# Two-layer hybrid stack of gated FFNs, S5 scan mixer and gMLP mixer

A Trainium2 kernel in Tile, and a series of changes to it. Each change is traced through the code, then its result is given.

The kernel runs six sublayers over 256 tokens held as two 128-token tiles `h[0]` and `h[1]`: four gated FFNs, one S5 mixer and one gMLP mixer. `Stream` loads weights by DMA in blocks of 2048 columns and splits each into a float32r `hi` and a remainder `lo`, with at most `N_SPLIT` blocks split and not yet done. Every split matmul is three TensorE passes into a PSUM accumulator, with the activations transposed and split into `xt` or, inside the FFN, into `gts` tiles. `close` runs a sublayer's last output blocks, adds the residual, normalises and transposes for the next sublayer. Preparation for a mixer sits in `ws.background`, one item per tick, and Tile orders engines by the tiles they read and write.

## The inputs

The reference program's inputs, by name, type and shape:

~~~text
x: float32 [1, 256, 1024]
ln_g: float32 [2, 3, 1024]
ln_b: float32 [2, 3, 1024]
ffn_w_in: float32 [2, 2, 1024, 5632]
ffn_w_out: float32 [2, 2, 2816, 1024]
s5_w_in: float32 [1, 1024, 1024]
s5_a_re: float32 [1, 64, 64]
s5_a_im: float32 [1, 64, 64]
s5_log_dt: float32 [1, 64]
s5_b_re: float32 [1, 64, 64, 16]
s5_b_im: float32 [1, 64, 64, 16]
s5_c_re: float32 [1, 64, 16, 64]
s5_c_im: float32 [1, 64, 16, 64]
s5_d: float32 [1, 1024]
s5_w_glu: float32 [1, 1024, 1024]
s5_b_glu: float32 [1, 1024]
s5_w_out: float32 [1, 1024, 1024]
g_w_in: float32 [1, 1024, 2048]
g_b_in: float32 [1, 2048]
g_ln_g: float32 [1, 1024]
g_ln_b: float32 [1, 1024]
g_w_s: float32 [1, 8, 128, 128]
g_b_s: float32 [1, 8, 128]
g_w_out: float32 [1, 1024, 1024]
~~~

## The kernel

This version passes the check below. Parts that the changes do not touch are left out, as marked.

~~~python
import math
from contextlib import ExitStack
import concourse.bass as bass
import concourse.tile as tile
from concourse import mybir
from concourse.masks import make_identity
from concourse._compat import with_exitstack
F32 = mybir.dt.float32
F32R = mybir.dt.float32r
I32 = mybir.dt.int32
AF = mybir.ActivationFunctionType
ALU = mybir.AluOpType
PSUM = bass.MemoryType.PSUM
P = 128
D = 1024
KD = D // P
SEQ = 256
DFF = 2816
FC = 256
NCH = DFF // FC
ALPHA = math.sqrt(2.0)
EPS = 1e-5
HEADS = 8
PAIRS = 32
CT = 8
T = 4
NS = SEQ // T
TWO_PI = (6.28125, 0.0019350051879882812, 3.019916050561733e-07)
LN2 = (0.693359375, -2.12194440e-4)
ROUND = 1.5 * 2.0 ** 23
SUB = 2048
SUBS = (("ffn", 0, 0), ("s5", 0, 1), ("ffn", 0, 2), ("ffn", 1, 0), ("gmlp", 1, 1), ("ffn", 1, 2))
N_SPLIT = 5
N_RAW = 3
N_Q = 6
N_SMALL = 18
class Stream:
    def __init__(self, nc, raw_pool, split_pool):
        self.nc, self.raw_pool, self.split_pool = nc, raw_pool, split_pool
        self.specs, self.raws, self.parts = [], {}, {}
        self.n_loaded = self.n_split = self.n_done = 0
        self.background = []
        self.limit = None
    def add(self, *parts):
        self.specs.append(parts)
        return len(self.specs) - 1
    def load(self):
        i = self.n_loaded
        raw = self.raw_pool.tile([P, SUB], F32, tag="raw", name=f"raw{i}")
        for dst, src in self.specs[i]:
            self.nc.sync.dma_start(out=dst(raw), in_=src)
        self.raws[i] = raw
        self.n_loaded += 1
    def next_block(self):
        i = self.n_split
        if i == self.n_loaded:
            self.load()
        raw = self.raws.pop(i)
        hi = self.split_pool.tile([P, SUB], F32R, tag="hi", name=f"hi{i}")
        lo = self.split_pool.tile([P, SUB], F32R, tag="lo", name=f"lo{i}")
        self.parts[i] = (hi, lo)
        self.n_split += 1
        return raw, hi, lo
    def split(self, pieces=1, eng=None):
        nc = self.nc
        eng = eng or [nc.vector]
        raw, hi, lo = self.next_block()
        w = SUB // pieces
        for p in range(pieces):
            s = slice(p * w, (p + 1) * w)
            nc.scalar.copy(hi[:, s], raw[:, s])
            eng[p % len(eng)].tensor_tensor(lo[:, s], raw[:, s], hi[:, s].bitcast(F32), op=ALU.subtract)
    def split_slowly(self):
        nc = self.nc
        raw, hi, lo = self.next_block()
        nc.scalar.copy(hi, raw)
        def rest(s):
            nc.vector.tensor_tensor(lo[:, s], raw[:, s], hi[:, s].bitcast(F32), op=ALU.subtract)
        return [lambda s=slice(p, p + SUB // 2): rest(s) for p in (0, SUB // 2)]
    def fill(self):
        end = len(self.specs) if self.limit is None else self.limit
        while self.n_loaded < end and self.n_loaded - self.n_split < N_RAW:
            self.load()
    def tick(self, n=1, pieces=1, eng=None):
        while n and self.n_split < len(self.specs) and self.n_split - self.n_done < N_SPLIT:
            self.split(pieces, eng)
            self.fill()
            n -= 1
        if self.background:
            self.background.pop(0)()
    def get(self, i):
        while self.n_split <= i:
            assert self.n_split - self.n_done < N_SPLIT
            self.tick()
        return self.parts[i]
    def done(self, i):
        self.parts.pop(i)
        self.n_done += 1
@with_exitstack
def hybrid(ctx: ExitStack, tc: tile.TileContext, a: dict, out: bass.AP, subs=SUBS):
    nc = tc.nc
    pool = lambda name, bufs, **kw: ctx.enter_context(tc.tile_pool(name=name, bufs=bufs, **kw))
# ... lines 103 to 112 left out
    ident = const.tile([P, P], F32, name="ident")
    make_identity(nc, ident)
    zero = const.tile([P, P], F32R, name="zero")
    nc.gpsimd.memset(zero.bitcast(F32), 0.0)
    mhalf = const.tile([P, 1], F32, name="mhalf")
    nc.gpsimd.memset(mhalf, -0.5)
    h = [const.tile([P, D], F32, name=f"h{t}") for t in range(2)]
    xt = xt_p.tile([P, 2, 2, KD, P], F32R, name="xt")
    xth, xtl = ([xt[:, t, j] for t in range(2)] for j in range(2))
    ws = Stream(nc, raw_p, split_p)
    def transpose_split(src, hi, lo, n, perm=False):
        ps = mm_p.tile([P, 512], F32, tag="mm", name="tps")
        for j in range(n):
            nc.tensor.transpose(ps[:, j * P:(j + 1) * P], src[:, j * P:(j + 1) * P], ident)
        v = ps[:, :n * P].rearrange("p (n t) -> p n t", n=n)
        if perm:
            v = v.rearrange("p n (k t) -> p n t k", t=T)
            hi, lo = (x.rearrange("p n (t k) -> p n t k", t=T) for x in (hi, lo))
        nc.scalar.copy(hi, v)
        nc.vector.tensor_tensor(lo, v, hi.bitcast(F32), op=ALU.subtract)
    def make_xt(t, perm=False):
        for g in range(2):
            s = slice(4 * g, 4 * g + 4)
            transpose_split(h[t][:, 512 * g:512 * g + 512], xth[t][:, s], xtl[t][:, s], 4, perm)
    def mm3(ps, xh, xl, wh, wl, start, stop):
        nc.tensor.matmul(ps, xh, wh, start=start, stop=False)
        nc.tensor.matmul(ps, xh, wl, start=False, stop=False)
        nc.tensor.matmul(ps, xl, wh, start=False, stop=stop)
    def mm3t(ps, wh, wl, k, start, stop):
        xh, xl = (xt[:, :, j, k] for j in range(2))
        nc.tensor.matmul(ps, wh, xh, start=start, stop=False)
        nc.tensor.matmul(ps, wh, xl, start=False, stop=False)
        nc.tensor.matmul(ps, wl, xh, start=False, stop=stop)
    def load_ln(li, si, eng):
        g = ln_p.tile([P, D], F32, tag="gam", name="gam")
        b = ln_p.tile([P, D], F32, tag="bet", name="bet")
        eng.dma_start(out=g, in_=a["ln_g"][li, si:si + 1, :].broadcast_to([P, D]))
        eng.dma_start(out=b, in_=a["ln_b"][li, si:si + 1, :].broadcast_to([P, D]))
        return g, b
    def rstd_of(mv, eps):
        rstd = st_p.tile([P, 2], F32, tag="rstd", name="rstd")
        nc.gpsimd.tensor_scalar(rstd[:, 0:1], mv[:, 1:2], eps, 1.0, op0=ALU.add, op1=ALU.mult)
        nc.gpsimd.tensor_tensor(rstd[:, 1:2], rstd[:, 0:1], mhalf, op=ALU.pow)
        return rstd[:, 1:2]
    def normalize(dst, src, mv, rstd, g, b):
        for n in range(2):
            s = slice(512 * n, 512 * n + 512)
            nc.vector.scalar_tensor_tensor(src[:, s], in0=src[:, s], scalar=mv[:, 0:1], in1=g[:, s], op0=ALU.subtract, op1=ALU.mult)
        for n in range(2):
            s = slice(512 * n, 512 * n + 512)
            nc.vector.scalar_tensor_tensor(dst[:, s], in0=src[:, s], scalar=rstd, in1=b[:, s], op0=ALU.mult, op1=ALU.add)
    def layernorm(t, acc, gb, hscale, eps):
        r = ln_p.tile([P, D], F32, tag="r", name="r", bufs=2)
        st = st_p.tile([P, 2, 6], F32, tag="bst", name="bst")
        for n in range(2):
            s = slice(512 * n, 512 * n + 512)
            nc.vector.scalar_tensor_tensor(r[:, s], in0=h[t][:, s], scalar=hscale, in1=acc[n], op0=ALU.mult, op1=ALU.add)
            nc.vector.bn_stats(st[:, n], r[:, s])
        mv = st_p.tile([P, 2], F32, tag="mv", name="mv")
        nc.vector.bn_aggr(mv, st)
        normalize(h[t], r, mv, rstd_of(mv, eps), *gb)
    def add_cols(w, col, width):
        ids = []
        for kh in range(2):
            src = w[512 * kh:512 * kh + 512, col:col + width].rearrange("(k p) n -> p k n", p=P)
            ids.append(ws.add((lambda raw: raw.rearrange("p (k n) -> p k n", k=4), src)))
        return ids
    def add_rows(w, row):
        src = w[row:row + 256, :].rearrange("(k p) n -> p k n", p=P)
        return ws.add((lambda raw: raw.rearrange("p (k n) -> p k n", k=2), src))
    def in_mm(ids, t, ps, ks):
        for k in ks:
            wh, wl = ws.get(ids[k // 4])
            s = slice(512 * (k % 4), 512 * (k % 4) + 512)
            mm3(ps, xth[t][:, k], xtl[t][:, k], wh[:, s], wl[:, s], k == 0, k == KD - 1)
    def done(ids):
        for i in ids:
            ws.done(i)
    def new_acc():
        return [acc_p.tile([P, 512], F32, tag="acc", name="acc") for _ in range(2)]
    def close(li, si, acc, blocks, mm, before, hscale, eps, first, last):
        gb = load_ln(li, si, nc.sync if first else nc.gpsimd)
        for t in range(2):
            for j, b in enumerate(blocks):
                before(t, j)
                for n, kt in [(0, 0), (0, 1), (1, 0), (1, 1)]:
                    mm(j, t, n, kt, acc[t][n])
                if t == 1:
                    ws.done(b)
                    if j == 0:
                        ws.tick()
                elif j < len(blocks) - 1:
                    ws.tick()
            if t == 1 and not last:
                make_xt(0, next_kind[li, si] == "s5")
                ws.tick(1, 2, [nc.gpsimd, nc.vector])
            layernorm(t, acc[t], gb, hscale, eps)
            if last:
                for n in range(2):
                    s = slice(512 * n, 512 * n + 512)
                    (nc.sync, nc.scalar)[n].dma_start(out=out[0, P * t:P * t + P, s], in_=h[t][:, s])
    def plan_ffn(li, fi, fine):
        w_in, w_out = a["ffn_w_in"][li, fi], a["ffn_w_out"][li, fi]
        ids = {"in": {}, "out": {}}
        def add_in(c):
            ids["in"][c] = []
            for kh in range(2):
                parts = []
                step = 2 if fine and c == 0 else 4
                for k in range(0, 4, step):
                    for g in range(2):
                        col = g * DFF + c * FC
                        row = 512 * kh + P * k
                        src = w_in[row:row + P * step, col:col + FC].rearrange("(k p) n -> p k n", p=P)
                        dst = lambda raw, g=g, k=k, step=step: raw.rearrange("p (k g n) -> p k g n", k=4, g=2)[:, k:k + step, g, :]
                        parts.append((dst, src))
                ids["in"][c].append(ws.add(*parts))
        add_in(0)
        add_in(1)
# ... lines 232 to 237 left out
    def ffn(ids, li, si, first, last):
# ... lines 239 to 241 left out
        def new_gt(c, m):
            if (c, m) not in gts:
                gts[c, m] = gt_p.tile([P, 2, SEQ], F32R, tag="gt", name="gt")
            return gts[c, m]
        def finish_g():
            while pend:
                c, t, g = pend.pop(0)
                ps = mm_p.tile([P, 2, P], F32, tag="mm", name="tps")
                for m in range(2):
                    nc.tensor.transpose(ps[:, m], g[:, m * P:(m + 1) * P], ident)
                for m in range(2):
                    hi, lo = (new_gt(c, m)[:, j, P * t:P * t + P] for j in range(2))
                    nc.scalar.copy(hi, ps[:, m])
                    nc.vector.tensor_tensor(lo, ps[:, m], hi.bitcast(F32), op=ALU.subtract)
        def in_act(c, t, ps):
            sgg = g_p.tile([P, 2, FC], F32, tag="sgg", name="sgg")
            sg, g = sgg[:, 0], sgg[:, 1]
            nc.scalar.activation(sg, ps[:, :FC], AF.Silu)
            nc.vector.tensor_tensor(g, ps[:, FC:], sg, op=ALU.mult)
            pend.append((c, t, g))
        def step_in(c, t):
            ps = mm_p.tile([P, 512], F32, tag="mm", name="ips")
# ... lines 264 to 272 left out
        def chunk_in(c):
            for m in range(2):
                ps = mm_p.tile([P, 2, SEQ], F32, tag="mm", name="ips")
# ... lines 276 to 287 left out
        def act_t(c, m, ps):
            sgg = g_p.tile([P, 2, SEQ], F32, tag="sgg", name="sgg")
            sg, g = sgg[:, 0], sgg[:, 1]
            x = new_gt(c, m)
            nc.scalar.activation(sg, ps[:, 0], AF.Silu)
            nc.vector.tensor_tensor(g, ps[:, 1], sg, op=ALU.mult)
            nc.scalar.copy(x[:, 0], g)
            nc.vector.tensor_tensor(x[:, 1], g, x[:, 0].bitcast(F32), op=ALU.subtract)
        def start_in():
            i = ids["in"][0]
            ps = [mm_p.tile([P, 512], F32, tag="mm", name="ips") for _ in range(2)]
# ... lines 299 to 309 left out
            done(i)
        def mm_out(c, t, n, kt, ps):
            gh, gl = (gts[c, kt][:, j, P * t:P * t + P] for j in range(2))
            wh, wl = ws.get(ids["out"][c])
            s = slice(D * kt + 512 * n, D * kt + 512 * n + 512)
            mm3(ps, gh, gl, wh[:, s], wl[:, s], c == 0 and kt == 0, c == NCH - 1 and kt == 1)
        def step_out(c, t):
            if c == 0:
                acc[t] = new_acc()
            for kt in range(2):
                for n in range(2):
                    mm_out(c, t, n, kt, acc[t][n])
            if t == 1:
                ws.done(ids["out"][c])
            ws.tick()
        if first:
            start_in()
            chunk_in(1)
        else:
            step_in(0, 0)
            step_in(1, 0)
# ... lines 331 to 334 left out
            chunk_in(c)
            if c < NCH - 1:
                step_out(c - 2, 0)
                step_out(c - 2, 1)
        c0 = NCH - 3
        close(li, si, acc, [ids["out"][c] for c in range(c0, NCH)], lambda j, t, n, kt, ps: mm_out(c0 + j, t, n, kt, ps),
              lambda t, j: None, 2 * ALPHA, 4 * EPS, first, last)
    def close_mixer(ids, li, si, before, hscale, eps, first, last):
        def mm(j, t, n, kt, ps):
            wh, wl = ws.get(ids[j])
            k = 2 * j + kt
            s = slice(D * kt + 512 * n, D * kt + 512 * n + 512)
            mm3(ps, xth[t][:, k], xtl[t][:, k], wh[:, s], wl[:, s], k == 0, k == KD - 1)
        close(li, si, [new_acc(), new_acc()], ids, mm, before, hscale, eps, first, last)
    def plan_gmlp():
        cols = [add_cols(a["g_w_in"][0], c, 512) for c in (1024, 1536, 0, 512)]
        return cols, [add_rows(a["g_w_out"][0], 256 * b) for b in range(4)]
    def load_gmlp(pool):
        row = lambda ap: ap.broadcast_to([P, ap.shape[-1]])
        b_v = pool.tile([P, D], F32, name="b_v")
        nc.gpsimd.dma_start(out=b_v, in_=row(a["g_b_in"][0:1, D:2 * D]))
        vg = pool.tile([P, D], F32, name="vg")
        nc.gpsimd.dma_start(out=vg, in_=row(a["g_ln_g"][0:1, :]))
        vb = pool.tile([P, D], F32, name="vb")
        nc.gpsimd.dma_start(out=vb, in_=row(a["g_ln_b"][0:1, :]))
        b_u = load_column(pool, a["g_b_in"][0, 0:D], "b_u")
        b_s = pool.tile([P, HEADS, P], F32, name="b_s")
        nc.gpsimd.dma_start(out=b_s.rearrange("p h i -> p (h i)"), in_=row(a["g_b_s"].rearrange("o h i -> o (h i)")))
        w_s = pool.tile([P, HEADS, P], F32, name="w_s")
        nc.gpsimd.dma_start(out=w_s, in_=a["g_w_s"][0].rearrange("h i j -> i h j"))
        w_st = pool.tile([P, HEADS, P], F32, name="w_st")
        return b_v, vg, vb, b_u, b_s, w_s, w_st
    def prepare_gmlp(par):
        w_s, w_st = par[5:]
        for q in range(2):
            ps = mm_p.tile([P, 512], F32, tag="mm", name="wps")
            for j in range(4):
                nc.tensor.transpose(ps[:, j * P:(j + 1) * P], w_s[:, 4 * q + j], ident)
            nc.scalar.copy(w_st[:, 4 * q:4 * q + 4], ps.rearrange("p (h i) -> p h i", h=4))
        nc.gpsimd.memset(w_st[64:128, :, 0:64], 0.0)
    def gmlp(plan, par, pool, li, si, first, last):
        cols, rows = plan
        b_v, vg, vb, b_u, b_s, _, w_st = par
        v = [pool.tile([P, D], F32, name=f"v{t}") for t in range(2)]
        u = [pool.tile([P, SEQ], F32, name=f"u{h}") for h in range(HEADS)]
        def step_v(c, t):
            ps = mm_p.tile([P, 512], F32, tag="mm", name="zps")
            in_mm(cols[c], t, ps, range(4))
            ws.tick()
            in_mm(cols[c], t, ps, range(4, KD))
            z = v[t][:, 512 * c:512 * c + 512]
            nc.vector.tensor_tensor(z, ps, b_v[:, 512 * c:512 * c + 512], op=ALU.add)
            nc.scalar.activation(z, z, AF.Gelu_apprx_tanh)
            if t == 1:
                done(cols[c])
            ws.tick()
        def step_u(hd):
            ids = cols[2 + hd // 4]
            ps = mm_p.tile([P, SEQ], F32, tag="mm", name="zps")
            for k in range(KD):
                wh, wl = ws.get(ids[k // 4])
                s = slice(512 * (k % 4) + P * (hd % 4), 512 * (k % 4) + P * (hd % 4) + P)
                mm3t(ps, wh[:, s], wl[:, s], k, k == 0, k == KD - 1)
            nc.scalar.activation(u[hd], ps, AF.Gelu_apprx_tanh, bias=b_u[:, hd:hd + 1])
            if hd % 4 == 3:
                done(ids)
            ws.tick()
        def norm_v(t):
            st = st_p.tile([P, 2, 6], F32, tag="bst", name="bst")
            for n in range(2):
                nc.vector.bn_stats(st[:, n], v[t][:, 512 * n:512 * n + 512])
            mv = st_p.tile([P, 2], F32, tag="mv", name="mv")
            nc.vector.bn_aggr(mv, st)
            normalize(v[t], v[t], mv, rstd_of(mv, EPS), vg, vb)
        def spatial(hd):
            ps = mm_p.tile([P, 2, 2, P], F32, tag="mm", name="sps")
            for j in range(2):
                for t in range(2):
                    nc.tensor.matmul(ps[:, j, t], v[t][:, (hd + j) * P:(hd + j + 1) * P], w_st[:, hd + j], start=True, stop=True)
            for j in range(2):
                us = u[hd + j].rearrange("p (t i) -> p t i", t=2)
                x = g_p.tile([P, 2, P], F32, tag="sgg", name="x")
                nc.vector.tensor_tensor(x, ps[:, j], b_s[:, hd + j].unsqueeze(1).broadcast_to([P, 2, P]), op=ALU.add)
                nc.vector.tensor_tensor(us, us, x, op=ALU.mult)
        def split_g(hd):
            us = u[hd].rearrange("p (t i) -> p t i", t=2)
            nc.scalar.copy(xt[:, :, 0, hd], us)
            nc.vector.tensor_tensor(xt[:, :, 1, hd], us, xt[:, :, 0, hd].bitcast(F32), op=ALU.subtract)
        step_v(0, 0)
        step_v(1, 0)
        make_xt(1)
        norm_v(0)
        step_v(0, 1)
        step_v(1, 1)
        norm_v(1)
        for hd in range(HEADS):
            step_u(hd)
            if hd >= 4 and hd % 2:
                spatial(hd - 5)
        spatial(4)
        for hd in range(4):
            split_g(hd)
        spatial(6)
        def before(t, j):
            if t == 0 and j in (1, 2):
                for hd in (2 * j + 2, 2 * j + 3):
                    split_g(hd)
        close_mixer(rows, li, si, before, ALPHA, EPS, first, last)
    def load_column(pool, src, name):
        t = pool.tile([P, CT], F32, name=name)
        with nc.allow_non_contiguous_dma(reason="1024 values, transposed"):
            nc.sync.dma_start(out=t, in_=src.rearrange("(j p) -> p j", p=P))
        return t
    def plan_s5():
        cols = [add_cols(a["s5_w_in"][0], c, 512) for c in (0, 512)]
        glu = [add_rows(a["s5_w_glu"][0], 256 * b) for b in range(4)]
        return cols, glu, [add_rows(a["s5_w_out"][0], 256 * b) for b in range(4)]
    def prepare_s5(sm, qp, dram):
        V, G = nc.vector, nc.gpsimd
        MUL, ADD, SUB = ALU.mult, ALU.add, ALU.subtract
        small = lambda name: sm.tile([P, PAIRS], F32, tag="sm", name=name, bufs=N_SMALL)
        big = lambda name, shape: qp.tile(shape, F32, tag="q", name=name)
        over = lambda x, n: x.unsqueeze(len(x.shape)).broadcast_to([*x.shape, n])
        def tt(e, o, x, y, op):
            e.tensor_tensor(o, x, y, op=op)
            return o
        def ts(e, o, x, s1, op0, s2, op1):
            e.tensor_scalar(o, x, s1, s2, op0=op0, op1=op1)
            return o
        load = nc.sync.dma_start
        m4 = sm.tile([P, PAIRS], F32, name="m4")
        val, zs = {}, []
        res = {"m4": m4, "rows": dram.tile([CT, P, 2, 4, P], F32, name="rows"), "tc": dram.tile([CT, P, D], F32, name="tc")}
        def loads():
            val["raw"] = sm.tile([PAIRS, 2, P], F32, tag="s5t", name="s5a")
            for j, nm in enumerate(("s5_a_re", "s5_a_im")):
                load(out=val["raw"][:, j], in_=a[nm][0].rearrange("(q g) p -> q (g p)", g=2))
            val["ldt"] = small("ldt")
# ... lines 473 to 497 left out
        def exp_end(name):
            for e in val["e"]:
                V.tensor_scalar(e.bitcast(I32), e.bitcast(I32), 23, None, op0=ALU.logical_shift_left)
                tt(G, val[name], val[name], e, MUL)
        def turn_a():
            ps = mm_p.tile([P, 512], F32, tag="mm", name="aps")
            for j in range(2):
                nc.tensor.transpose(ps[:, PAIRS * j:PAIRS * j + PAIRS], val["raw"][:, j], ident[:PAIRS, :PAIRS])
            for j, nm in enumerate(("ar", "ai")):
                val[nm] = small(nm)
                nc.scalar.copy(val[nm], ps[:, PAIRS * j:PAIRS * j + PAIRS])
            exp(val["ldt"], "dt")
        def angle():
            exp_end("dt")
            th, n, x = tt(G, small("th"), val["ai"], val["dt"], MUL), small("n"), small("x")
            ts(G, n, th, 1.0 / (2.0 * math.pi), MUL, ROUND, ADD)
            ts(G, n, n, -ROUND, ADD, 1.0, MUL)
            for part in TWO_PI:
                ts(G, x, n, -part, MUL, 0.0, ADD)
                tt(G, th, th, x, ADD)
            ts(G, th, th, 3.1415925, ALU.min, -3.1415925, ALU.max)
            val["th"] = th
        def magnitude():
            exp(tt(G, small("adr"), val["ar"], val["dt"], MUL), "mag")
        def sines():
            cs, sn = small("cs"), small("sn")
            nc.scalar.activation(cs, val["th"], AF.Sin, scale=0.5)
            nc.scalar.activation(sn, val["th"], AF.Sin)
            val["cs"], val["sn"] = cs, sn
            exp_end("mag")
# ... lines 528 to 566 left out
        def spread():
            cq = val["fac"][:, T:].rearrange("p a b c -> p (a b c)").rearrange("p (r j s) -> p r j s", r=2, s=4)
            for t in range(T):
                for sq in range(4):
                    G.tensor_copy(cq[32 * t:32 * t + 32, :, :, sq], val["cf"][t][32 * sq:32 * sq + 32])
            val["cq"] = cq
# ... lines 573 to 587 left out
        def grow(x, level, z):
            L = 1 << level
            zc, zn = (over(v, L) for v in z)
            c, s = (x[:, j, :, 0:L] for j in range(2))
            oc, os = (x[:, j, :, L:2 * L] for j in range(2))
            if "tmp" not in val:
                val["tmp"] = sm.tile([P, 256], F32, tag="s5t", name="s5t")
            t = val["tmp"][:, 0:z[0].shape[1] * L].rearrange("p (q k) -> p q k", k=L)
            tt(G, oc, c, zc, MUL)
            tt(G, t, s, zn, MUL)
            tt(G, oc, oc, t, SUB)
            tt(G, os, c, zn, MUL)
            tt(G, t, s, zc, MUL)
            tt(G, os, os, t, ADD)
        def base_table(level):
            if level == 0:
                val["base"] = ln_p.tile([P, 2, PAIRS, 16], F32, tag="gam", name="base")
                G.memset(val["base"][:, 0, :, 0:1], 1.0)
                G.memset(val["base"][:, 1, :, 0:1], 0.0)
            grow(val["base"], level, zs[level + 1])
        def table(ct, level):
            q = slice(4 * ct, 4 * ct + 4)
            if level == 4:
                val["tb"] = gt_p.tile([P, 2, 4, NS], F32, tag="gt", name="tb")
                for j in range(2):
                    G.tensor_copy(val["tb"][:, j, :, 0:16], val["base"][:, j, q])
            grow(val["tb"], level, [z[:, q] for z in zs[level + 1]])
            if level == 5:
                G.dma_start(out=res["tc"][ct, :, 0:512], in_=val["tb"].rearrange("p j q k -> p (j q k)"))
        def load_b(j):
            nm = ("s5_b_re", "s5_b_im")[j]
            bq = val["bq", j] = qp.tile([P, PAIRS, 4, 16], F32, tag="c", name=f"bq{j}", bufs=2)
            src = a[nm][0].rearrange("(q g) (b p) c -> g b p q c", g=2, b=2)
            for sq in range(4):
                load(out=bq[0:32, :, sq], in_=src[sq // 2, sq % 2])
        def copy_b(j, n):
            nc.scalar.copy(val["bq", j][n:2 * n], val["bq", j][0:n])
        def b_rows(j, part):
            if "s" not in val:
                val["s"] = ln_p.tile([P, 8, 4, 2, 16], F32, tag="bet", name="s")
                V.memset(val["s"], 0.0)
            h = slice(8 * part, 8 * part + 8)
            prod = big("prod", [P, 2, 8, 4, 16])
            for i in range(2):
                tt(V, prod[:, i], val["bq", i][:, h], over(val["cq"][:, i ^ j, h], 16), MUL)
            for g in range(2):
                x = slice(2 * g, 2 * g + 2)
                tt(V, val["s"][:, :, x, g], prod[:, 0, :, x], prod[:, 1, :, x], (SUB, ADD)[j])
        def b_turn(j, part):
            w = big("w", [P, 8, P])
            V.transpose(w.rearrange("p j s -> p (j s)"), val["s"].rearrange("p j s g c -> p (j s g c)"))
            load(out=res["rows"][2 * part:2 * part + 2, :, j].rearrange("t p q s -> p t q s"),
                 in_=w.rearrange("p (t q) s -> p t q s", t=2))
        def b_load():
            b = val["b"] = big("b", [P, 2, PAIRS, 16])
            for j, nm in enumerate(("s5_b_re", "s5_b_im")):
                load(out=b[:, j], in_=a[nm][0].rearrange("(q g) p c -> (g p) q c", g=2))
            val["bar"] = [ln_p.tile([P, PAIRS, 2, 16], F32, tag="r", name=f"bar{j}", bufs=2) for j in range(2)]
            for x in val["bar"]:
                G.memset(x, 0.0)
        def b_bar(j):
            prod = big("prod", [P, 2, PAIRS, 16])
            for i in range(2):
                tt(V, prod[:, i], val["b"][:, i], over(val["cf"][T - 1][:, i ^ j], 16), MUL)
            for g in range(2):
                s = slice(64 * g, 64 * g + 64)
                tt(V, val["bar"][j][s, :, g], prod[s, 0], prod[s, 1], (SUB, ADD)[j])
        def c_load(j):
            cz = val["cz", j] = big(f"cz{j}", [P, PAIRS, 32])
            V.memset(cz, 0.0)
            src = a[("s5_c_re", "s5_c_im")[j]][0].rearrange("(q g) c (b p) -> g b c q p", g=2, b=2)
            for sq in range(4):
                r = 32 * sq + 16 * (sq // 2)
                load(out=cz[r:r + 16], in_=src[sq // 2, sq % 2])
        def c_turn(j):
            x = qp.tile([P, 2, PAIRS, 32], F32, tag="c", name=f"cm{j}", bufs=2)
            val["c", 0, j], val["c", 1, j] = x[:, 0], x[:, 1]
            res["c", j] = x
            V.transpose(x[:, 0].rearrange("p q c -> p (q c)"), val["cz", j].rearrange("p q c -> p (q c)"))
            if j:
                V.tensor_scalar(x[:, 0], x[:, 0], -1.0, None, op0=MUL)
        def c_lam(d, j, part, e):
            if part == 0:
                if d > 1:
                    val["c", d, j] = big("cl", [P, PAIRS, 32])
                tt(e, val["c", d, j], val["c", d - 1, j], over(val["lr"], 32), MUL)
            elif part == 1:
                val["t4"] = big("t4", [P, PAIRS, 32])
                tt(e, val["t4"], val["c", d - 1, 1 - j], over(val["li"], 32), MUL)
            else:
                tt(e, val["c", d, j], val["c", d, j], val["t4"], (ADD, SUB)[j])
                if d > 1:
                    s = 512 + 256 * (d - 2) + 128 * j
                    nc.gpsimd.dma_start(out=res["tc"][:, :, s:s + 128].rearrange("t p x -> p t x"),
                                        in_=val["c", d, j].rearrange("p (t q) c -> p t (q c)", t=CT))
        def k_products(d):
            if d == 0:
                val["k"] = big("k", [P, CT, 3, 32])
                res["k"] = dram.tile([P, CT * 3 * 32], F32, name="kd")
            n = 2 if d == 0 else 1
            ps = mm_p.tile([P, CT, n, 32], F32, tag="mm", name="kps")
            for ct in range(CT):
                for j in range(2):
                    for q in range(4):
                        rhs = res["c", j][:, :, 4 * ct + q] if d == 0 else val["c", d, j][:, 4 * ct + q].unsqueeze(1)
                        nc.tensor.matmul(ps[32 * q:32 * q + 32, ct], val["bar"][j][:, 4 * ct + q].rearrange("p g c -> p (g c)"),
                                         rhs, start=j == 0, stop=j == 1, tile_position=(0, 32 * q))
            nc.scalar.copy(val["k"][:, :, d:d + n], ps)
            if d:
                nc.gpsimd.dma_start(out=res["k"], in_=val["k"].rearrange("p t d c -> p (t d c)"))
        def call(f, *args):
            return lambda: f(*args)
        none = lambda: None
        work_p = [loads] + [none] * 4 + [turn_a] + [none] * 3 + [angle, magnitude] + [none] * 3 + [sines, lambdas, none, coefs, spread]
        work_p += [seed] * 7 + [call(base_table, l) for l in range(4)]
        work_p += [call(table, ct, l) for ct in range(CT) for l in range(4, 6)]
        work_v = [none] * 2 + [call(load_b, j) for j in range(2)] + [b_load] + [none] * 5 + [call(copy_b, j, n) for j in range(2) for n in (32, 64)]
        work_v += [none] * 6 + [call(b_bar, j) for j in range(2)] + [call(c_load, j) for j in range(2)]
        for part in range(4):
            for j in range(2):
                work_v += [call(b_rows, j, part), call(b_turn, j, part)]
        work_v += [call(c_turn, j) for j in range(2)]
        work_v += [call(c_lam, 1, j, part, V) for j in range(2) for part in range(3)]
        work_p += [none] * (len(work_v) - len(work_p))
        work_p += [call(c_lam, d, j, part, G) for d in (2, 3) for j in range(2) for part in range(3)]
        work_v += [none] * 5 + [call(k_products, 0)] + [none] * 5 + [call(k_products, 2)]
        n = max(len(work_p), len(work_v))
        work_p += [none] * (n - len(work_p))
        work_v += [none] * (n - len(work_v))
        ws.background += [call(lambda x, y: (x(), y()), x, y) for x, y in zip(work_p, work_v)]
        return res
    def s5(plan, res, qp, li, si, first, last):
        cols, glu, rows = plan
        V, G = nc.vector, nc.gpsimd
        MUL, ADD, SUB = ALU.mult, ALU.add, ALU.subtract
        y = [ln_p.tile([P, 4, SEQ], F32, tag="r", name="y", bufs=2) for _ in range(2)]
        uu = [qp.tile([P, 16, 2, NS // 2], F32, tag="q", name="uu") for _ in range(2)]
        w = [qp.tile([P, 2, 4, P], F32, tag="q", name="w") for _ in range(2)]
        tcs = [qp.tile([P, D], F32, tag="q", name="tc") for _ in range(2)] + [ln_p.tile([P, D], F32, tag="gam", name="tc")]
        buf, pend = {}, []
        def buffers():
            buf["yps"] = [mm_p.tile([P, 512], F32, tag="mm", name="yps")[:, 0:SEQ] for _ in range(2)]
        def early_buffers():
            t = [gt_p.tile([P, 2, 4, NS], F32, tag="gt", name="rot") for _ in range(7)]
            buf.update(p=t[0:2], v=t[2], s=t[3], o=t[4:6], h=t[6],
                       pps=[mm_p.tile([P, 2, 4, NS], F32, tag="mm", name="pps") for _ in range(2)])
        def step(c, t, mid=lambda: None):
            ps = acc_p.tile([P, 512], F32, tag="acc", name="ups")
            in_mm(cols[c], t, ps, range(4))
            mid()
            in_mm(cols[c], t, ps, range(4, KD))
            ut = g_p.tile([P, 512], F32, tag="sgg", name="ut")
            nc.scalar.copy(ut, ps)
            V.transpose(uu[c][:, :, t], ps.rearrange("p (q c) -> p q c", c=32))
            pend.append((c, t, ut))
            if t == 1:
                done(cols[c])
        def turn_u():
            c, t, ut = pend.pop(0)
            ps = acc_p.tile([P, 4, P], F32, tag="acc", name="tu")
            for j in range(4):
                nc.tensor.transpose(ps[:, j], ut[:, P * j:P * j + P], ident)
            dst = y[c].rearrange("p j (t h k) -> p j t h k", t=T, h=2)[:, :, :, t]
            nc.scalar.copy(dst, ps.rearrange("p j (t k) -> p j t k", t=T))
        def load_w(ct):
            nc.sync.dma_start(out=w[ct % 2], in_=res["rows"][ct])
        def load_tc(ct):
            nc.sync.dma_start(out=tcs[ct % 3], in_=res["tc"][ct])
        def inject(ct):
            ps = buf["pps"][ct % 2]
            for j in range(2):
                for q in range(4):
                    rhs = uu[ct // 4][:, 4 * (ct % 4) + q].rearrange("p h k -> p (h k)")
                    nc.tensor.matmul(ps[:, j, q], w[ct % 2][:, j, q], rhs, start=True, stop=True)
        def turned(dst, src, ct):
            tab = tcs[ct % 3][:, 0:512].rearrange("p (j q k) -> p j q k", j=2, q=4)
            for j in range(2):
                V.tensor_tensor(dst[j], src, tab[:, j].unsqueeze(1).broadcast_to([P, 2, 4, NS]), op=MUL)
        def sums(dst, src, ops):
            c, s = src
            for j in range(2):
                x, z = (c[:, 0], s[:, 1]) if j == 0 else (c[:, 1], s[:, 0])
                G.tensor_tensor(dst[:, j], x, z, op=ops[j])
        def scan(ct):
            for j in range(2):
                for q in range(4):
                    f = res["m4"][:, 4 * ct + q:4 * ct + q + 1].broadcast_to([P, NS])
                    V.tensor_tensor_scan(buf["s"][:, j, q], f, buf["v"][:, j, q], 0.0, op0=MUL, op1=ADD)
# ... lines 776 to 795 left out
        def activate(ct):
            yc = y[ct // 4][:, ct % 4]
            V.scalar_tensor_tensor(yc, in0=yc, scalar=res["d"][:, ct:ct + 1], in1=buf["yps"][ct % 2], op0=MUL, op1=ADD)
            nc.scalar.activation(yc, yc, AF.Gelu_apprx_tanh)
            nc.scalar.copy(yx(ct, 0), yc.rearrange("p (t k) -> p t k", t=2))
        def yx(ct, j):
            return xt[:, :, j, ct]
        def split_y(ct):
            yc = y[ct // 4][:, ct % 4]
            G.tensor_tensor(yx(ct, 1), yc.rearrange("p (t k) -> p t k", t=2), yx(ct, 0).bitcast(F32), op=SUB)
        acc = []
        def open_gate():
            for _ in range(4):
                x = acc_p.tile([P, 2, 256], F32, tag="acc", name="gacc")
                nc.tensor.matmul(x.rearrange("p n t -> p (n t)"), zero, zero.unsqueeze(1).broadcast_to([P, 4, P]), start=True, stop=False)
                acc.append(x)
        def gate(ct):
# ... lines 813 to 820 left out
            if ct % 2:
                ws.done(glu[ct // 2])
        def half(n):
            return (buf["p"][0], buf["p"][1], buf["v"], buf["s"])[n // 2][:, n % 2].rearrange("p q k -> p (q k)")
        def tanh(n):
            nc.scalar.activation(half(n), acc[n // 2][:, n % 2], AF.Tanh, bias=res["bg"][:, n:n + 1], scale=0.5)
        def finish(n):
            x = half(n)
            z = buf["o"][n % 2][:, 0].rearrange("p q k -> p (q k)")
            V.scalar_tensor_tensor(z.rearrange("p (k t) -> p t k", t=T), in0=x.rearrange("p (t k) -> p t k", t=T), scalar=1.0,
                                   in1=y[n // 4][:, n % 4].rearrange("p (t k) -> p t k", t=T), op0=ADD, op1=MUL)
            z = z.rearrange("p (t k) -> p t k", t=2)
            nc.scalar.copy(yx(n, 0), z)
            V.tensor_tensor(yx(n, 1), z, yx(n, 0).bitcast(F32), op=SUB)
# ... lines 835 to 856 left out
        kd = ln_p.tile([P, CT, 3, 32], F32, tag="bet", name="kd")
# ... lines 858 to 864 left out
        for i in range(CT + 2):
# ... lines 866 to 891 left out
            if i == 1:
                ws.limit = None
            ws.fill()
            if i in (0, 1, 2, 3, 4, 5, 7):
                slow()
        while later:
            rest()
        tanh(0)
        for n in range(CT):
            if n + 1 < CT:
                tanh(n + 1)
            finish(n)
        close_mixer(rows, li, si, lambda t, j: None, 2 * ALPHA, 4 * EPS, first, last)
    next_kind = {x[1:]: y[0] for x, y in zip(subs, subs[1:])}
    with tc.manual_schedule():
        plans = []
        for n, (kind, li, si) in enumerate(subs):
            if kind == "ffn":
                plans.append(plan_ffn(li, si // 2, n == 0))
            elif kind == "gmlp":
                plans.append(plan_gmlp())
            else:
                plans.append(plan_s5())
        nc.sync.dma_start(out=h[0], in_=a["x"][0, 0:P, :])
        ws.load()
        nc.sync.dma_start(out=h[1], in_=a["x"][0, P:2 * P, :])
        ws.fill()
        kinds = [k for k, _, _ in subs]
        if kinds[0] != "ffn":
            make_xt(0, kinds[0] == "s5")
        stack = None
        for n, (kind, li, si) in enumerate(subs):
            first, last = n == 0, n == len(subs) - 1
            nxt = kinds[n + 1] if kind == "ffn" and not last else kind
            if nxt != "ffn":
                if stack is None:
                    stack = ExitStack()
                    if nxt == "gmlp":
                        gm = stack.enter_context(tc.tile_pool(name="gm", bufs=1))
                        par = load_gmlp(gm)
                        ws.background += [lambda: None] * 12 + [lambda: prepare_gmlp(par)]
                    else:
                        sm = stack.enter_context(tc.tile_pool(name="sm", bufs=1))
                        qp = stack.enter_context(tc.tile_pool(name="qp", bufs=N_Q))
                        dr = stack.enter_context(tc.tile_pool(name="dr", bufs=1, space=bass.MemoryType.DRAM))
                        res = prepare_s5(sm, qp, dr)
            if kind == "s5" or kind == "gmlp":
                print("left", len(ws.background))
                while ws.background:
                    ws.background.pop(0)()
            if kind == "ffn":
                ffn(plans[n], li, si, first, last)
            elif kind == "gmlp":
                gmlp(plans[n], par, gm, li, si, first, last)
            else:
                s5(plans[n], res, qp, li, si, first, last)
            if kind != "ffn":
                stack.close()
                stack = None
_INS = ["x", "ln_g", "ln_b", "ffn_w_in", "ffn_w_out", "s5_w_in", "s5_a_re", "s5_a_im", "s5_log_dt", "s5_b_re", "s5_b_im",
        "s5_c_re", "s5_c_im", "s5_d", "s5_w_glu", "s5_b_glu", "s5_w_out", "g_w_in", "g_b_in", "g_ln_g", "g_ln_b",
        "g_w_s", "g_b_s", "g_w_out"]
def kernel(**inputs):
# ... lines 955 to 959 left out
    for name in _INS:
        v = _np.ascontiguousarray(inputs[name])
        arrays[f"in_{name}"] = v
        aps[name] = nc.dram_tensor(f"in_{name}", v.shape, mybir.dt.from_np(v.dtype), kind="ExternalInput").ap()
    out = nc.dram_tensor("out_0", (1, SEQ, D), F32, kind="ExternalOutput").ap()
# ... lines 965 to 969 left out
~~~

## The check

Each version is built for the chip and then run in the instruction-level simulator with its race detector on. The run must end, and the outputs must be finite and agree with the reference within bounds. A version can fail by a data race (a PSUM bank conflict among them), a semaphore race, a deadlock, NaN or inf, wrong values, a read of memory that it has not written, or a refusal by the build. The simulator fills memory that was never written with NaN and refuses most reads of bytes that still belong to an earlier tile. Tile gives a tile its slot at its first write; tiles of one tag take their slots in the order in which the code first writes them, while other ready work may be reordered; a deadlock over slots is found when the kernel is built.

## Change 1, to the kernel above

~~~diff
--- before.py
+++ after.py
@@ -382,12 +382,14 @@
             in_mm(cols[c], t, ps, range(4))
             ws.tick()
             in_mm(cols[c], t, ps, range(4, KD))
+            if t == 1:
+                done(cols[c])
+            ws.tick()
+            return c, t, ps
+        def act_v(c, t, ps):
             z = v[t][:, 512 * c:512 * c + 512]
             nc.vector.tensor_tensor(z, ps, b_v[:, 512 * c:512 * c + 512], op=ALU.add)
             nc.scalar.activation(z, z, AF.Gelu_apprx_tanh)
-            if t == 1:
-                done(cols[c])
-            ws.tick()
         def step_u(hd):
             ids = cols[2 + hd // 4]
             ps = mm_p.tile([P, SEQ], F32, tag="mm", name="zps")
~~~

The change cuts `step_v` in two: it now ends after the matmuls, `done` and a tick and returns `c, t, ps`, and the bias add and Gelu move into a new function, `act_v`. Two things are to be checked: whether every half of `v[0]` and `v[1]` is written before `norm_v` reads it, and whether `done(cols[c])` still follows the last matmul that reads those blocks.

In the new text `step_v` ends at `return c, t, ps`. The bias add into `z` and the Gelu on `z`, which give `v[t]` its first values, stand in `act_v`. The body of `gmlp`, printed whole, still has `step_v(0, 0)`, `step_v(1, 0)`, `step_v(0, 1)` and `step_v(1, 1)` as bare statements, so each returned tuple is dropped and `act_v` is called nowhere.

After `make_xt(1)` comes `norm_v(0)`, whose first instruction, `nc.vector.bn_stats`, reads columns 0 to 511 of `v0`. Nothing has written them. Pool `gm` opens after `stack.close()` has given back `sm` and `qp`, so `v0` lies over bytes that still belong to S5's tiles, `tc` among them, and the read is refused. A chip would normalise those stale values.

`done(cols[c])` runs only for `t == 1`, after `in_mm(cols[c], t, ps, range(4, KD))`, and both calls with t = 0 come earlier. Each block is released after its last matmul, so that place holds.

Verdict: it reads memory that it has not written, or goes out of bounds.

Result: the version read memory that it had not written, or went out of bounds.

~~~text
RuntimeError: Attempt to read data for sbuf tensor v0_7232 (id: 668) accessed memory that's potentially conflicting with
  - tc_2608 (line 728, id: 294)
~~~

## Change 2, to the kernel above

~~~diff
--- before.py
+++ after.py
@@ -190,17 +190,16 @@
             ws.done(i)
     def new_acc():
         return [acc_p.tile([P, 512], F32, tag="acc", name="acc") for _ in range(2)]
-    def close(li, si, acc, blocks, mm, before, hscale, eps, first, last):
+    def close(li, si, acc, blocks, mm, hscale, eps, first, last):
         gb = load_ln(li, si, nc.sync if first else nc.gpsimd)
         for t in range(2):
             for j, b in enumerate(blocks):
-                before(t, j)
                 for n, kt in [(0, 0), (0, 1), (1, 0), (1, 1)]:
                     mm(j, t, n, kt, acc[t][n])
                 if t == 1:
                     ws.done(b)
                     if j == 0:
-                        ws.tick()
+                        ws.tick(1, 2, [nc.gpsimd, nc.vector])
                 elif j < len(blocks) - 1:
                     ws.tick()
             if t == 1 and not last:
@@ -338,14 +337,20 @@
                 step_out(c - 2, 1)
         c0 = NCH - 3
         close(li, si, acc, [ids["out"][c] for c in range(c0, NCH)], lambda j, t, n, kt, ps: mm_out(c0 + j, t, n, kt, ps),
-              lambda t, j: None, 2 * ALPHA, 4 * EPS, first, last)
-    def close_mixer(ids, li, si, before, hscale, eps, first, last):
+              2 * ALPHA, 4 * EPS, first, last)
+    def close_mixer(ids, li, si, operand, hscale, eps, first, last):
         def mm(j, t, n, kt, ps):
             wh, wl = ws.get(ids[j])
             k = 2 * j + kt
             s = slice(D * kt + 512 * n, D * kt + 512 * n + 512)
-            mm3(ps, xth[t][:, k], xtl[t][:, k], wh[:, s], wl[:, s], k == 0, k == KD - 1)
-        close(li, si, [new_acc(), new_acc()], ids, mm, before, hscale, eps, first, last)
+            mm3(ps, *operand(k, t), wh[:, s], wl[:, s], k == 0, k == KD - 1)
+        acc = [new_acc(), new_acc()]
+        for t in range(2):
+            for n, kt in [(0, 0), (0, 1), (1, 0), (1, 1)]:
+                mm(0, t, n, kt, acc[t][n])
+        ws.done(ids[0])
+        ws.tick()
+        close(li, si, acc, ids[1:], lambda j, *args: mm(j + 1, *args), hscale, eps, first, last)
     def plan_gmlp():
         cols = [add_cols(a["g_w_in"][0], c, 512) for c in (1024, 1536, 0, 512)]
         return cols, [add_rows(a["g_w_out"][0], 256 * b) for b in range(4)]
@@ -382,12 +387,14 @@
             in_mm(cols[c], t, ps, range(4))
             ws.tick()
             in_mm(cols[c], t, ps, range(4, KD))
+            if t == 1:
+                done(cols[c])
+            ws.tick()
+            return c, t, ps
+        def act_v(c, t, ps):
             z = v[t][:, 512 * c:512 * c + 512]
             nc.vector.tensor_tensor(z, ps, b_v[:, 512 * c:512 * c + 512], op=ALU.add)
             nc.scalar.activation(z, z, AF.Gelu_apprx_tanh)
-            if t == 1:
-                done(cols[c])
-            ws.tick()
         def step_u(hd):
             ids = cols[2 + hd // 4]
             ps = mm_p.tile([P, SEQ], F32, tag="mm", name="zps")
@@ -416,30 +423,27 @@
                 x = g_p.tile([P, 2, P], F32, tag="sgg", name="x")
                 nc.vector.tensor_tensor(x, ps[:, j], b_s[:, hd + j].unsqueeze(1).broadcast_to([P, 2, P]), op=ALU.add)
                 nc.vector.tensor_tensor(us, us, x, op=ALU.mult)
+        gated = []
         def split_g(hd):
-            us = u[hd].rearrange("p (t i) -> p t i", t=2)
-            nc.scalar.copy(xt[:, :, 0, hd], us)
-            nc.vector.tensor_tensor(xt[:, :, 1, hd], us, xt[:, :, 0, hd].bitcast(F32), op=ALU.subtract)
-        step_v(0, 0)
-        step_v(1, 0)
+            x = (gt_p if hd < 7 else g_p).tile([P, 2, SEQ], F32R, tag="gt" if hd < 7 else "sgg", name="gated")
+            nc.scalar.copy(x[:, 0], u[hd])
+            nc.vector.tensor_tensor(x[:, 1], u[hd], x[:, 0].bitcast(F32), op=ALU.subtract)
+            gated.append(x)
+        pend = [step_v(0, 0), step_v(1, 0)]
         make_xt(1)
+        for x in pend:
+            act_v(*x)
         norm_v(0)
-        step_v(0, 1)
-        step_v(1, 1)
+        for c in range(2):
+            act_v(*step_v(c, 1))
         norm_v(1)
         for hd in range(HEADS):
             step_u(hd)
-            if hd >= 4 and hd % 2:
-                spatial(hd - 5)
-        spatial(4)
-        for hd in range(4):
-            split_g(hd)
-        spatial(6)
-        def before(t, j):
-            if t == 0 and j in (1, 2):
-                for hd in (2 * j + 2, 2 * j + 3):
-                    split_g(hd)
-        close_mixer(rows, li, si, before, ALPHA, EPS, first, last)
+            if hd >= 4:
+                spatial(2 * hd - 8)
+                for x in range(2):
+                    split_g(2 * hd - 8 + x)
+        close_mixer(rows, li, si, lambda k, t: [gated[k][:, j, P * t:P * t + P] for j in range(2)], ALPHA, EPS, first, last)
     def load_column(pool, src, name):
         t = pool.tile([P, CT], F32, name=name)
         with nc.allow_non_contiguous_dma(reason="1024 values, transposed"):
@@ -901,7 +905,7 @@
             if n + 1 < CT:
                 tanh(n + 1)
             finish(n)
-        close_mixer(rows, li, si, lambda t, j: None, 2 * ALPHA, 4 * EPS, first, last)
+        close_mixer(rows, li, si, lambda k, t: (xth[t][:, k], xtl[t][:, k]), 2 * ALPHA, 4 * EPS, first, last)
     next_kind = {x[1:]: y[0] for x, y in zip(subs, subs[1:])}
     with tc.manual_schedule():
         plans = []
~~~

The change puts gMLP's gated values in `gated` tiles, splits `step_v`, reorders `spatial` and `split_g`, runs the first output block of `close_mixer` ahead of `close`, and shares one split with GpSimd. Two things are to be checked: whether the eight `gated` tiles get slots of `gt` and `sgg` and keep them until their last matmul, and whether `close_mixer` accumulates each `k` once with its own block.

`split_g` draws heads 0 to 6 from tag `gt` and head 7 from `sgg`, each 2 x 256 four-byte words per partition, the size of the FFN's tiles of those tags. `early_buffers` already keeps seven `gt` tiles in `buf`. The FFN's `gts` had their last matmuls in its own `close`, and `ws.background` is empty before `gmlp`, so `gt` is asked for by nothing else here. The other `sgg` tiles, the `x` of `spatial`, are first written before head 7's tile and read at once by VectorE. Each slot is kept until its matmuls are done.

In `close_mixer`, `mm` uses k = 2j + kt. The new loop runs j = 0 on `ids[0]` for both t, starting at k = 0. `close` gets `ids[1:]` and `mm(j + 1, *args)`, giving k = 2 to 7 and stopping at 7. Each of four accumulators takes eight k once, and `gated` is appended in head order 0 to 7.

`act_v` runs for both c before each `norm_v(t)`, so `v` is written. `split_g` no longer writes `xt`, which `step_u(5)` to `step_u(7)` still read. The two `zps` tiles open across `make_xt(1)` and its two `tps` tiles make four of tag `mm`, as many as S5's `pps` and `yps`.

Verdict: it passes the check.

Result: the version passed the check.

## Change 3, on top of change 2

~~~diff
--- before.py
+++ after.py
@@ -190,10 +190,11 @@
             ws.done(i)
     def new_acc():
         return [acc_p.tile([P, 512], F32, tag="acc", name="acc") for _ in range(2)]
-    def close(li, si, acc, blocks, mm, hscale, eps, first, last):
+    def close(li, si, acc, blocks, mm, before, hscale, eps, first, last):
         gb = load_ln(li, si, nc.sync if first else nc.gpsimd)
         for t in range(2):
             for j, b in enumerate(blocks):
+                before(t, j)
                 for n, kt in [(0, 0), (0, 1), (1, 0), (1, 1)]:
                     mm(j, t, n, kt, acc[t][n])
                 if t == 1:
@@ -337,20 +338,20 @@
                 step_out(c - 2, 1)
         c0 = NCH - 3
         close(li, si, acc, [ids["out"][c] for c in range(c0, NCH)], lambda j, t, n, kt, ps: mm_out(c0 + j, t, n, kt, ps),
-              2 * ALPHA, 4 * EPS, first, last)
-    def close_mixer(ids, li, si, operand, hscale, eps, first, last):
+              lambda t, j: None, 2 * ALPHA, 4 * EPS, first, last)
+    def close_mixer(ids, li, si, before, hscale, eps, first, last):
         def mm(j, t, n, kt, ps):
             wh, wl = ws.get(ids[j])
             k = 2 * j + kt
             s = slice(D * kt + 512 * n, D * kt + 512 * n + 512)
-            mm3(ps, *operand(k, t), wh[:, s], wl[:, s], k == 0, k == KD - 1)
+            mm3(ps, xth[t][:, k], xtl[t][:, k], wh[:, s], wl[:, s], k == 0, k == KD - 1)
         acc = [new_acc(), new_acc()]
         for t in range(2):
             for n, kt in [(0, 0), (0, 1), (1, 0), (1, 1)]:
                 mm(0, t, n, kt, acc[t][n])
         ws.done(ids[0])
         ws.tick()
-        close(li, si, acc, ids[1:], lambda j, *args: mm(j + 1, *args), hscale, eps, first, last)
+        close(li, si, acc, ids[1:], lambda j, *args: mm(j + 1, *args), before, hscale, eps, first, last)
     def plan_gmlp():
         cols = [add_cols(a["g_w_in"][0], c, 512) for c in (1024, 1536, 0, 512)]
         return cols, [add_rows(a["g_w_out"][0], 256 * b) for b in range(4)]
@@ -443,7 +444,7 @@
                 spatial(2 * hd - 8)
                 for x in range(2):
                     split_g(2 * hd - 8 + x)
-        close_mixer(rows, li, si, lambda k, t: [gated[k][:, j, P * t:P * t + P] for j in range(2)], ALPHA, EPS, first, last)
+        close_mixer(rows, li, si, lambda t, j: None, ALPHA, EPS, first, last)
     def load_column(pool, src, name):
         t = pool.tile([P, CT], F32, name=name)
         with nc.allow_non_contiguous_dma(reason="1024 values, transposed"):
@@ -905,7 +906,7 @@
             if n + 1 < CT:
                 tanh(n + 1)
             finish(n)
-        close_mixer(rows, li, si, lambda k, t: (xth[t][:, k], xtl[t][:, k]), 2 * ALPHA, 4 * EPS, first, last)
+        close_mixer(rows, li, si, lambda t, j: None, 2 * ALPHA, 4 * EPS, first, last)
     next_kind = {x[1:]: y[0] for x, y in zip(subs, subs[1:])}
     with tc.manual_schedule():
         plans = []
~~~

The change gives `close` and `close_mixer` the `before` argument again and makes the matmuls of `close_mixer` take their operands from `xth` and `xtl`, while `split_g` keeps writing `gated` tiles. Two things are to be checked: whether `xth` and `xtl` hold the gated values when gMLP's output matmuls read them, and whether `close` receives its arguments in matching order from both callers.

`split_g` in the version it starts from writes `x[:, 0]` and `x[:, 1]` of a new tile and appends it to `gated`; it does not write `xt`. What fills `xt` for gMLP is `make_xt(0, ...)` in the preceding FFN's `close` and `make_xt(1)` in `gmlp`, and both store the transposed `h`, the sublayer's input. `step_u` only reads it.

With this change `mm` in `close_mixer` passes `xth[t][:, k], xtl[t][:, k]` to `mm3`, for k = 0 to 7 and both t. All eight products per accumulator multiply `g_w_out` by the input activations, and the eight `gated` tiles are read by no matmul. Every byte is written and finite, and Tile orders the reads after `make_xt`, so nothing is refused. The residual sum gets the wrong mixer output, and the last FFN carries it to `out`.

The signature is `close(li, si, acc, blocks, mm, before, hscale, eps, first, last)`. The FFN passes `lambda t, j: None` in sixth place, and `close_mixer` passes `before` there. S5's `finish` writes `xt` through `yx`, so S5 is unharmed. The arguments match; the operand is what fails.

Verdict: it gives wrong values.

Result: the version gave wrong values.

~~~text
output 0 (1, 256, 1024): relative error 1.286e+00 (under 2e-2 is asked for); farthest at (0, 126, 701): 3.115825891494751 for -2.742962598800659
~~~

## Change 4, on top of change 2

This one passes the check and is taken as given; a later change starts from it.

~~~diff
--- before.py
+++ after.py
@@ -618,14 +618,15 @@
             grow(val["tb"], level, [z[:, q] for z in zs[level + 1]])
             if level == 5:
                 G.dma_start(out=res["tc"][ct, :, 0:512], in_=val["tb"].rearrange("p j q k -> p (j q k)"))
-        def load_b(j):
+        def load_b(j, half):
             nm = ("s5_b_re", "s5_b_im")[j]
-            bq = val["bq", j] = qp.tile([P, PAIRS, 4, 16], F32, tag="c", name=f"bq{j}", bufs=2)
+            bq = val["bq", j, half] = big(f"bq{j}", [P, 16, 4, 16])
             src = a[nm][0].rearrange("(q g) (b p) c -> g b p q c", g=2, b=2)
             for sq in range(4):
-                load(out=bq[0:32, :, sq], in_=src[sq // 2, sq % 2])
-        def copy_b(j, n):
-            nc.scalar.copy(val["bq", j][n:2 * n], val["bq", j][0:n])
+                load(out=bq[0:32, :, sq], in_=src[sq // 2, sq % 2][:, 16 * half:16 * half + 16])
+        def copy_b(j, half, n):
+            bq = val["bq", j, half]
+            nc.scalar.copy(bq[n:2 * n], bq[0:n])
         def b_rows(j, part):
             if "s" not in val:
                 val["s"] = ln_p.tile([P, 8, 4, 2, 16], F32, tag="bet", name="s")
@@ -633,7 +634,8 @@
             h = slice(8 * part, 8 * part + 8)
             prod = big("prod", [P, 2, 8, 4, 16])
             for i in range(2):
-                tt(V, prod[:, i], val["bq", i][:, h], over(val["cq"][:, i ^ j, h], 16), MUL)
+                bq = val["bq", i, part // 2][:, 8 * (part % 2):8 * (part % 2) + 8]
+                tt(V, prod[:, i], bq, over(val["cq"][:, i ^ j, h], 16), MUL)
             for g in range(2):
                 x = slice(2 * g, 2 * g + 2)
                 tt(V, val["s"][:, :, x, g], prod[:, 0, :, x], prod[:, 1, :, x], (SUB, ADD)[j])
@@ -705,16 +707,26 @@
         work_p = [loads] + [none] * 4 + [turn_a] + [none] * 3 + [angle, magnitude] + [none] * 3 + [sines, lambdas, none, coefs, spread]
         work_p += [seed] * 7 + [call(base_table, l) for l in range(4)]
         work_p += [call(table, ct, l) for ct in range(CT) for l in range(4, 6)]
-        work_v = [none] * 2 + [call(load_b, j) for j in range(2)] + [b_load] + [none] * 5 + [call(copy_b, j, n) for j in range(2) for n in (32, 64)]
-        work_v += [none] * 6 + [call(b_bar, j) for j in range(2)] + [call(c_load, j) for j in range(2)]
-        for part in range(4):
-            for j in range(2):
-                work_v += [call(b_rows, j, part), call(b_turn, j, part)]
-        work_v += [call(c_turn, j) for j in range(2)]
-        work_v += [call(c_lam, 1, j, part, V) for j in range(2) for part in range(3)]
-        work_p += [none] * (len(work_v) - len(work_p))
-        work_p += [call(c_lam, d, j, part, G) for d in (2, 3) for j in range(2) for part in range(3)]
-        work_v += [none] * 5 + [call(k_products, 0)] + [none] * 5 + [call(k_products, 2)]
+        work_p += [none] * 4 + [call(c_lam, d, j, part, G) for d in (2, 3) for j in range(2) for part in range(3)]
+        work_v = {}
+        def place(at, step, *items):
+            for i, x in enumerate(items):
+                work_v.setdefault(at + i * step, []).append(x)
+        copies = lambda half: [call(copy_b, j, half, n) for j in range(2) for n in (32, 64)]
+        rows = lambda part: [call(f, j, part) for j in range(2) for f in (b_rows, b_turn)]
+        place(2, 1, *[call(c_load, j) for j in range(2)])
+        place(4, 1, b_load, *[call(load_b, j, 0) for j in range(2)])
+        place(9, 1, *[call(c_turn, j) for j in range(2)])
+        place(11, 1, *copies(0))
+        place(18, 1, *[call(c_lam, 1, j, part, V) for j in range(2) for part in range(3)])
+        place(24, 1, call(b_bar, 0), call(b_bar, 1))
+        place(27, 1, *rows(0), *rows(1))
+        place(34, 1, call(k_products, 0))
+        place(33, 2, *[call(load_b, j, 1) for j in range(2)])
+        place(38, 1, *copies(1))
+        place(41, 1, *rows(2), *rows(3))
+        place(61, 1, call(k_products, 2))
+        work_v = [(lambda fs: lambda: [f() for f in fs])(work_v.get(i, [])) for i in range(max(work_v) + 1)]
         n = max(len(work_p), len(work_v))
         work_p += [none] * (n - len(work_p))
         work_v += [none] * (n - len(work_v))
~~~

## Change 5, to the kernel above

~~~diff
--- before.py
+++ after.py
@@ -194,7 +194,6 @@
         gb = load_ln(li, si, nc.sync if first else nc.gpsimd)
         for t in range(2):
             for j, b in enumerate(blocks):
-                before(t, j)
                 for n, kt in [(0, 0), (0, 1), (1, 0), (1, 1)]:
                     mm(j, t, n, kt, acc[t][n])
                 if t == 1:
~~~

The change removes the call `before(t, j)` from the block loop of `close`, leaving the parameter and its callers as they are. Two things are to be checked: whether `split_g` has run for all eight heads before the output matmuls of gMLP read `xth` and `xtl`, and whether the other callers of `close` pass a `before` that has no effect.

In `gmlp` the direct loop is `for hd in range(4): split_g(hd)`, so it covers heads 0 to 3. Heads 4 to 7 are split only inside `before`: at t = 0, j = 1 gives heads 4 and 5, and j = 2 gives heads 6 and 7. `close_mixer` hands `before` on to `close`, whose block loop no longer calls it.

Columns 4 to 7 of `xt` therefore keep what `make_xt(0, ...)` and `make_xt(1)` stored, the transposed `h`. In `mm`, k = 2j + kt, so blocks j = 0 and 1 read gated heads 0 to 3, while blocks j = 2 and 3 read k = 4 to 7, four of the eight products in each accumulator. Those four multiply `g_w_out` by the sublayer's input. The bytes are written and ordered, so nothing is refused, but the sum is wrong, and the final FFN passes it on to `out`.

The FFN's call of `close` and S5's call of `close_mixer` both pass `lambda t, j: None`. For them the removed line did nothing, so the damage comes from gMLP alone.

Verdict: it gives wrong values.

Result: the version gave wrong values.

~~~text
output 0 (1, 256, 1024): relative error 7.519e-01 (under 2e-2 is asked for); farthest at (0, 52, 980): 2.100773811340332 for -1.5338307619094849
~~~

## Change 6, on top of change 4

~~~diff
--- before.py
+++ after.py
@@ -707,7 +707,7 @@
         work_p = [loads] + [none] * 4 + [turn_a] + [none] * 3 + [angle, magnitude] + [none] * 3 + [sines, lambdas, none, coefs, spread]
         work_p += [seed] * 7 + [call(base_table, l) for l in range(4)]
         work_p += [call(table, ct, l) for ct in range(CT) for l in range(4, 6)]
-        work_p += [none] * 4 + [call(c_lam, d, j, part, G) for d in (2, 3) for j in range(2) for part in range(3)]
+        work_p += [none] * 3 + [call(c_lam, d, j, part, G) for d in (2, 3) for j in range(2) for part in range(3)]
         work_v = {}
         def place(at, step, *items):
             for i, x in enumerate(items):
~~~

The change shortens the padding ahead of the GpSimd `c_lam` items in `work_p` from four empty items to three, so each runs one tick earlier. Two things are to be checked: whether the `cl` and `t4` tiles can still get slots of tag `q` beside those of `b_rows` and `b_turn`, and whether `k_products(2)` still follows the `c_lam` items whose results it reads.

`work_p` has 19 items through `spread`, then 7 `seed`, 4 `base_table` and 16 `table`: ticks 0 to 45. Three empty items fill 46 to 48, so the twelve `c_lam` items take 49 to 60. `place(41, 1, *rows(2), *rows(3))` puts its eight items at 41 to 48. The last `prod` is first written at 47 and the last `w` at 48, so every one precedes the first `cl`. No `work_v` item stands at 49, so tag `q` sees the same sequence of first writes.

From 49 that sequence is `cl`, `t4` four times over. A `t4` is last read by part 2, before the next `cl`. A d = 3 `cl` ends with the DMA of its own part 2. The two d = 2 tiles and `k` stay for `k_products(2)`. That makes `k`, four `cl` and one `t4`, six names for `N_Q = 6`, each wait being on earlier instructions.

`k_products(2)` stays at tick 61. The d = 2 items it reads run at 49 to 54, and its `k` tile dates from tick 34.

Verdict: it passes the check.

Result: the version passed the check.

## Change 7, on top of change 2

~~~diff
--- before.py
+++ after.py
@@ -199,7 +199,7 @@
                 if t == 1:
                     ws.done(b)
                     if j == 0:
-                        ws.tick(1, 2, [nc.gpsimd, nc.vector])
+                        ws.tick()
                 elif j < len(blocks) - 1:
                     ws.tick()
             if t == 1 and not last:
~~~

The change makes the tick after the first block of the second token tile in `close` a plain `ws.tick()`, so its weight block is split in one piece with the subtraction on VectorE. Two things are to be checked: whether `hi` and `lo` of that block are fully written before a matmul reads them, and whether the order of splits and `done` calls still leaves `Stream.get` a free slot.

A plain `ws.tick()` calls `split` with `pieces` = 1 and `eng` None, which becomes `[nc.vector]`. Then w = 2048 and the single slice covers columns 0 to 2047: one ScalarE copy writes all of `hi`, and one VectorE subtraction writes all of `lo`. Matmuls take both tiles from `ws.get`, and Tile makes each wait for the writers of the columns it reads.

`pieces` and `eng` go only to `split`. The loop in `tick` runs with n = 1, raises `n_split` by at most one and stops when `n_split - n_done` reaches 5. `ws.done(b)` stands just before this tick, so one block has been given back. In `close_mixer`, `ids[0]` is done before `close`, which keeps three blocks open. A `get` of the third that is still unsplit sees a difference of at most 2, below 5, so its assertion holds.

VectorE can also read and write these SBUF tiles, and the slot it needs is released by matmuls of a finished block, which are issued earlier and wait for none of this split.

Verdict: it passes the check.

Result: the version passed the check.

## Change 8, to the kernel above

~~~diff
--- before.py
+++ after.py
@@ -429,17 +429,11 @@
         norm_v(1)
         for hd in range(HEADS):
             step_u(hd)
-            if hd >= 4 and hd % 2:
-                spatial(hd - 5)
-        spatial(4)
-        for hd in range(4):
-            split_g(hd)
-        spatial(6)
-        def before(t, j):
-            if t == 0 and j in (1, 2):
-                for hd in (2 * j + 2, 2 * j + 3):
-                    split_g(hd)
-        close_mixer(rows, li, si, before, ALPHA, EPS, first, last)
+            if hd >= 4:
+                spatial(2 * hd - 8)
+                for x in range(2):
+                    split_g(2 * hd - 8 + x)
+        close_mixer(rows, li, si, lambda t, j: None, ALPHA, EPS, first, last)
     def load_column(pool, src, name):
         t = pool.tile([P, CT], F32, name=name)
         with nc.allow_non_contiguous_dma(reason="1024 values, transposed"):
~~~

The change runs `spatial` and two `split_g` calls after each `step_u` from the fifth head on, and passes `close_mixer` a `before` that does nothing. Two things are to be checked: whether the columns of `xt` that `split_g` writes are no longer needed by a later `step_u`, and whether `spatial` has updated both heads of `u` before `split_g` reads them.

`step_u(hd)` loops `for k in range(KD)` and calls `mm3t`, which reads `xt[:, :, j, k]` for all eight k and both j. It expects the transposed `h` there. `split_g(hd)` writes `xt[:, :, 0, hd]` and `xt[:, :, 1, hd]`, columns of the same tile.

After the change, the turn hd = 4 ends with `split_g(0)` and `split_g(1)`. `step_u(5)` then reads k = 0 and 1 as gated values. The turn hd = 5 overwrites columns 2 and 3, so `step_u(6)` reads four wrong columns, and `step_u(7)` reads six. Tile orders each of these reads after the write that stands before it in the code, so there is no race and no unwritten byte; heads 5, 6 and 7 of `u` are simply computed from the wrong operand. They enter the output product and spread over every column of `out`.

`spatial(2 * hd - 8)` updates `u[2 * hd - 8]` and the next head before both are split: 0 and 1 at hd = 4, up to 6 and 7 at hd = 7, each already made by `step_u`. That place holds.

Verdict: it gives wrong values.

Result: the version gave wrong values.

~~~text
output 0 (1, 256, 1024): relative error 1.293e+00 (under 2e-2 is asked for); farthest at (0, 34, 774): 2.8453927040100098 for -3.2397985458374023
~~~
